# A change to a kernel

A Trainium2 kernel in raw Bass. Each change is traced through the code before it is run; then its result is given, and at the end why.

## The inputs

From the reference program:

~~~python
D_MODEL = 1024
BATCH = 1
SEQ = 512
DEPTH = 1
DEC_BATCH = 8
DEC_SEQ = 8
PAST_LEN = 2048
PAGE_SIZE = 128
MIX_WIDTH = D_MODEL
HEAD_DIM = 64
NSA_HEADS = 8
NSA_KV_HEADS = 2
NSA_GROUP = NSA_HEADS // NSA_KV_HEADS
NSA_WIDTH = NSA_HEADS * HEAD_DIM
KV_WIDTH = NSA_KV_HEADS * HEAD_DIM
CMP_BLOCK = 32
CMP_HIDDEN = 2 * HEAD_DIM
SEL_BLOCK = 64
TOP_N = 16
WINDOW = 512
Q_BLOCK = 128
N_BRANCH = 3
ATTN_SCALE = HEAD_DIM ** -0.5
MLSTM_HEADS = 4
MLSTM_WIDTH = MIX_WIDTH - NSA_WIDTH
MLSTM_DH = MLSTM_WIDTH // MLSTM_HEADS
MLSTM_CONV = 4
MLSTM_CHUNK = 64
D_FF = ((8 * D_MODEL // 3 + 127) // 128) * 128
FFN_CONV = 3
EPS = 1e-6
NEG_INF = -1e30
SEL_PRIORITY = 1e4
IN_SPLITS = (NSA_WIDTH, 2 * KV_WIDTH, 2 * KV_WIDTH, 2 * KV_WIDTH, NSA_HEADS * N_BRANCH,
             MLSTM_WIDTH, MLSTM_WIDTH, MLSTM_WIDTH, MLSTM_HEADS, MLSTM_HEADS)
N_IN = sum(IN_SPLITS)
kernel_name = 'hymba_mlstm_nsa_convffn_step'
~~~

The reference program's inputs, by name, type and shape:

~~~text
x_prompt: float32 [1, 512, 1024]
x_sample: float32 [8, 8, 1024]
cache_cmp: float32 [1, 160, 128, 2, 2, 64]
cache_sel: float32 [1, 160, 128, 2, 2, 64]
state_win: float32 [1, 8, 512, 2, 2, 64]
state_mlstm_C: float32 [1, 8, 4, 128, 128]
state_mlstm_n: float32 [1, 8, 4, 128]
state_mlstm_m: float32 [1, 8, 4]
state_mlstm_conv: float32 [1, 8, 3, 512]
state_ffn_conv: float32 [1, 8, 2, 5632]
page_table: int32 [8, 16]
g_mix: float32 [1, 1024]
w_in: float32 [1, 1024, 2848]
w_out: float32 [1, 1024, 1024]
w_mconv: float32 [1, 4, 512]
b_mconv: float32 [1, 512]
w_mq: float32 [1, 4, 128, 128]
w_mk: float32 [1, 4, 128, 128]
b_ig: float32 [1, 4]
b_fg: float32 [1, 4]
g_mhead: float32 [1, 4, 128]
m_skip: float32 [1, 512]
pe_cmp: float32 [1, 2, 32, 64]
w_cmp1: float32 [1, 2, 2048, 128]
w_cmp2: float32 [1, 2, 128, 64]
g_nsa: float32 [1, 512]
g_ffn: float32 [1, 1024]
w_up: float32 [1, 1024, 5632]
w_fconv: float32 [1, 3, 5632]
w_down: float32 [1, 2816, 1024]
g_final: float32 [1024]
~~~

## The kernel

This version passes the check below. Parts that the changes do not touch are left out, as marked.

~~~python
import concourse.bass as bass
from concourse import mybir
from contextlib import ExitStack
F32 = mybir.dt.float32
I32 = mybir.dt.int32
F32R = mybir.dt.float32r
ALU = mybir.AluOpType
ACT = mybir.ActivationFunctionType
AX = mybir.AxisListType
P = 128
D = 1024
KD = D // P
SEQ = 512
NB, TS = 8, 8
NSMP = NB * TS
T = SEQ + NSMP
TA, TB = 288, 288
UA, UB = 256, 320
SBUF_END = 229375
NTILE = 5
TROWS = [P] * 4 + [NSMP]
PAST, PAGE = 2048, 128
HD, KVH, GRP = 64, 2, 4
HEADS = KVH * GRP
MH = 4
DFF = 2816
NFF = DFF // P
WIN = 512
NIN = 2848
EPS = 1e-6
NEG = -1e30
SCALE = HD ** -0.5
KSCALE = P ** -0.5
# ... lines 34 to 36 left out
SLABF = 2048
WGW = 88
WGF = 744
UPW = 3 + SEQ + NB * (3 + TS)
# ... lines 41 to 43 left out
V_GMIX, V_GFFN, V_GNSA, V_SKIP, V_GHEAD, V_BCONV, V_WCONV, V_PE, V_GFIN = 0, 8, 16, 20, 24, 28, 32, 48, 80
V_ROWS = 88
V_MCS = 88
V_N = V_MCS + 4 * 24
V_COLS = V_N + NB * MH
def hybrid_decoder_layer(nc, A, O):
    ctx = ExitStack()
    with ctx:
# ... lines 52 to 57 left out
        def S(name):
            if name not in made:
                made[name] = ctx.enter_context(nc.semaphore(name))
            return made[name]
        banks = ctx.enter_context(nc.psum_tensor("banks", [P, 8, 512], F32))
        ps = [banks[:, i, :] for i in range(8)]
# ... lines 64 to 70 left out
        ident = sb("ident", [P, P])
        ones = sb("ones", [P, P])
# ... lines 73 to 75 left out
        winmask = sb("winmask", [P, WIN])
        newmask = sb("newmask", [P, TS])
        gsum = sb("gsum", [P, P])
        selh = sb("selh", [MH, MH, P])
        small = sb("small", [P, 8])
        vcol = sb("vcol", [P, V_COLS])
        idx = sb("idx", [P, NB], I32)
# ... lines 83 to 85 left out
        RA, RA_r = sb2("RA", [P, 5248])
        RB, RB_r = sb2("RB", [P, 8192])
        RC, RC_r = sb2("RC", [P, 17412])
# ... lines 89 to 94 left out
        gb = sb("gb", [MH, 2])
# ... lines 96 to 100 left out
        qT = c["qT"].rearrange("p (g t) -> p g t", g=GRP)
        Qbd = c["Qbd"].rearrange("p (b r) -> p b r", b=NB)
        uT = c["uT"][:, 0:MH * UPW].rearrange("p (k t) -> p k t", k=MH)
        oatt = c["uT"][:, 0:NTILE * 512].rearrange("p (i f) -> p i f", i=NTILE)
        ucT = c["ucT"].rearrange("p (k t) -> p k t", k=MH)
        moT = c["moT"].rearrange("p (k t) -> p k t", k=MH)
        kv = c["kv"].rearrange("p (i f) -> p i f", i=NTILE)
        mv = c["mv"].rearrange("p (i h e) -> p i h e", i=NTILE, h=MH)
# ... lines 109 to 114 stand in the diff
        xin_hi, xin_lo = xnT_r[:, :, :], xT_r[:, :, :]
        ss = sb("ss", [P, 2, NTILE])
        b1 = carve(RB, [("", 4 * T), ("vrows", P), ("mcs", MH * P), ("nrows", P),
                        ("wrow", WIN), ("mod", P), ("part", 8), ("newk", 8)])
        vrows, nrows = b1["vrows"], b1["nrows"]
        mcs = b1["mcs"]
# ... lines 121 to 125 left out
        irow, frow = a3["irow"][0:MH, :], a3["frow"][0:MH, :]
        b3 = carve(RB, [("w1c", 2 * 16 * P), ("w2c", 2 * HD), ("wg", WGF)])
        w1c = b3["w1c"].rearrange("p (k c n) -> p k c n", k=2, c=16)
        w2c = b3["w2c"].rearrange("p (k n) -> p k n", k=2)
        wg = b3["wg"][:, 0:KD * WGW].rearrange("p (k n) -> p k n", k=KD)
        wg_lo, wg_hi = RB_r[:, 4224:4224 + WGF], RA_r[:, 2864:2864 + WGF]
        gtT = RA[0:24, 1776:1776 + T]
        raw = [ring[:, q // 2, SLABF * (q % 2):SLABF * (q % 2 + 1)] for q in range(4)]
        raw_lo = [ring_r[:, q // 2, SLABF * (q % 2):SLABF * (q % 2 + 1)] for q in range(4)]
        RAW_OF = [0, 1, 2, 3, 0, 1, 2, 3, 2, 3, 2]
# ... lines 136 to 184 left out
        SLOT_OF = [0, 1, 2, 3, 4, 0, 1, 2]
# ... lines 186 to 245 left out
        w_in = A["w_in"][0].rearrange("(k p) n -> p k n", p=P)
        SLABS = [None, None, 1304, 1560, 512, 768, 1024, 1816, 2072, 2328, 2584]
        jobs = [(n, "q", i) for n in (0, 1) for i in (2 * n, 2 * n + 1)] + [(1, "gates", 0)]
        jobs += [(n, "mu", i) for n in (2, 3) for i in (2 * n - 4, 2 * n - 3)]
        jobs += [(n, "kv", i) for n in (4, 5, 6) for i in range(5)]
        jobs += [(n, "mv", i) for n in (7, 8) for i in range(5)]
# ... lines 252 to 265 stand in the diff
            else:
                nv += 1
            evac.append((na, nv))
        def of_rows(bank, i):
            return bank[:, 0:256] if i < 4 else bank[NSMP:P, 0:256]
# ... lines 271 to 281 left out
        def out_dma(eng, dst, src, slow=False):
            outs[0] += 16
            return eng.dma_start(dst, src, allow_slow_non_contiguous=slow).then_inc(S("stored"), 16)
# ... lines 285 to 293 left out
        def _(pool):
            g = nc.gpsimd
            wrow = b1["wrow"].bitcast(I32).rearrange("p (j q) -> p j q", j=4)
            mod = b1["mod"].bitcast(I32).rearrange("p (q g t) -> p q g t", q=4, g=GRP)
            src = A["page_table"]
# ... lines 299 to 311 stand in the diff
            g.iota(b1["part"].bitcast(I32)[:, 0:1], [[0, 1]], base=0, channel_multiplier=1)
            g.iota(b1["newk"].bitcast(I32), [[1, TS]], base=0, channel_multiplier=0)
            g.iota(mod, [[0, 4], [0, GRP], [1, TS]], base=0, channel_multiplier=0)
            g.iota(wrow, [[1, 4], [4, P]], base=0, channel_multiplier=0).then_inc(S("pool_step"), 1)
            g.memset(uT, 0.0)
            g.memset(Qbd, 0.0).then_inc(S("pool_step"), 1)
# ... lines 318 to 321 left out
            g.memset(selh[:], 1.0).then_inc(S("filled"), 1)
            pool.wait_ge(S("filled"), 2)
# ... lines 324 to 331 left out
            sv = smask[0:NSMP, :].rearrange("p (b t) -> p b t", b=NB)
# ... lines 333 to 335 left out
            g.affine_select(out=gv, in_=gv, compare_op=ALU.is_ge, fill=0.0, base=0,
                            pattern=[[-32, 4], [0, 32]], channel_multiplier=1).then_inc(S("filled"), 1)
            pool.wait_ge(S("filled"), 3)
            g.affine_select(out=sv, in_=sv, compare_op=ALU.is_ge, fill=NEG, base=0,
# ... lines 340 to 345 stand in the diff
            pool.wait_ge(S("ev_act"), evac[kv_job][0])
            pool.wait_ge(S("ev_dve"), evac[kv_job][1])
            for br, (op, os) in enumerate((("cmp_p", "cmp_s"), ("sel_p", "sel_s"), ("win_p", None))):
                out_dma(pool, O[op][0, 0].rearrange("(i p) k h d -> p i (k h d)", p=P), kv[:, 0:4, br * 256:br * 256 + 256])
                if os:
                    out_dma(pool, O[os][0].rearrange("b t k h d -> (b t) (k h d)"), kv[0:NSMP, 4, br * 256:br * 256 + 256])
# ... lines 352 to 358 stand in the diff
            for b in range(2):
                pool.wait_ge(S("job"), slab_last[5 if b == 0 else 10] + 1)
                gather(pool_cmp, b, idx[:, b:b + 1])
            for b in range(2, NB):
# ... lines 363 to 365 left out
            for i in range(4):
                pool.dma_start(ring[8 * i:8 * i + 8, 0, :].rearrange("r (j n) -> r j n", j=16),
                               kv[:, i, 0:256]).then_inc(S("own_in"), 16)
            pool.wait_ge(S("c_packed"), 2 * 9)
            def selected_rows(b):
                g.indirect_dma_start(slots[SLOT_OF[b]], None, pool_sel,
                                     bass.IndirectOffsetOnAxis(ap=idx[:, b:b + 1], axis=0)).then_inc(S(f"sel_in{SLOT_OF[b]}"), 16)
# ... lines 373 to 416 left out
            for u in range(NU):
# ... lines 418 to 422 left out
                if LO_AT <= u < LO_AT + 8:
# ... lines 424 to 426 left out
                    g.tensor_tensor(wlo[:, at], wraw[:, at], wohi[0][:, at].bitcast(F32), ALU.subtract).then_inc(S("wo_lo"), 1)
# ... lines 428 to 438 left out
        def square_sum_pe(pe, n, k):
            pe.wait_ge(S("norm_sq"), KD * (n - 2) + k + 1)
            nc.tensor.matmul(ps[6][:, 0:TA], ones[:], sq[:, k % 2, 0:TA], start=(k == 0), stop=(k == KD - 1))
            nc.tensor.matmul(ps[7][:, 0:TB], ones[:], sq[:, k % 2, TA:T], start=(k == 0),
                             stop=(k == KD - 1)).then_inc(S("norm_summed"), 1)
# ... lines 444 to 456 stand in the diff
                    act.wait_ge(S("job"), slab_last[n - 2] + 1)
# ... lines 458 to 499 stand in the diff
                    k = (n - CONV_JOB - 1) // 2
                    act.wait_ge(S("m_conv"), k + 1)
                    a.activation(ucT[:, k, 0:SEQ], conv[:, k % 2, 0:SEQ], ACT.Silu, bias=vcol[:, V_BCONV + k:V_BCONV + k + 1])
                    a.activation(ucT[:, k, SEQ:T].rearrange("p (b t) -> p b t", b=NB),
                                 conv_sample(k), ACT.Silu,
                                 bias=vcol[:, V_BCONV + k:V_BCONV + k + 1]).then_inc(S("m_uc"), 1)
                if n == GATE_JOB:
                    act.wait_ge(S("gates_dve"), 1)
                    a.activation(r0, r0, ACT.Exp, scale=-1.0).then_inc(S("act_stat"), 1)
                    act.wait_ge(S("act_stat"), 3)
                    a.activation(r0, r0, ACT.Ln, bias=small[0:MH, 3:4]).then_inc(S("act_stat"), 1)
                if n == GATE_JOB + 3:
                    act.wait_ge(S("gates_dve"), 2)
                    a.activation(frow, r3, ACT.Exp, scale=-1.0)
# ... lines 514 to 520 stand in the diff
            def compress_act(b, s, w):
                for kvi in range(2):
                    for f in (1, 3):
# ... lines 524 to 526 left out
                        a.activation(XT[:, f, 0:4 * w], ps[f][:, 0:4 * w], ACT.Copy).then_inc(S("c_xa"), 1)
                    act.wait_ge(S("c_mm"), b * 8 + (4 * kvi + 4 + 4))
                    act.wait_ge(S("c_kc"), b * 2 + (kvi + 1))
                    a.activation(hid[:, s, kvi, 0:w], ps[4 + kvi][:, 0:w], ACT.Silu,
                                 bias=hb[:, kvi:kvi + 1]).then_inc(S("c_hid"), 1)
# ... lines 532 to 535 left out
            def projected_act(h):
# ... lines 537 to 539 left out
                a.activation(mk[:, 0:4, :], ps[4][:, :].rearrange("p (i d) -> p i d", i=4), ACT.Copy,
                             scale=KSCALE).then_inc(S("m_proja"), 1)
            def decays(h):
                act.wait_ge(S("m_e"), h + 1)
                for j in range(4):
                    dg = E[:, EOFF[j]:EOFF[j] + P]
                    a.activation(dg, dg, ACT.Exp)
                    if j < 3:
                        a.activation(E[:, EOFF[j] + P:EOFF[j + 1]], ps[3][:, (j + 1) * P:SEQ], ACT.Exp,
                                     bias=rcol[:, 0, j, h:h + 1])
                a.activation(E[0:NSMP, EW:EW + NSMP], E[0:NSMP, EW:EW + NSMP], ACT.Exp).then_inc(S("m_x"), 1)
            def head_squares(h):
                act.wait_ge(S("m_numd"), h + 1)
                for i in range(NTILE):
                    rows = TROWS[i]
                    last = a.activation(W[0:rows, i * P:(i + 1) * P], hs[0:rows, i, h, 0:P], ACT.Square,
                                        accum_out=s2[0:rows, 4 * i + h:4 * i + h + 1])
# ... lines 557 to 582 left out
            def exp_cmp(p):
                act.wait_ge(S("s_cb"), p + 1)
                for b2 in range(2):
                    r = slice(64 * b2, 64 * b2 + 64)
                    last = a.activation(pcd[r, r], ps[7][r, 16:80], ACT.Exp, bias=cols[p % 2][r, 0:1], scale=SCALE,
                                        accum_out=cols[p % 2][r, 1:2])
# ... lines 589 to 740 left out
            def squares(s, mn):
                act.wait_ge(S("d_turned"), mn)
                act.wait_ge(S("d_sq"), mn)
                for i in range(NTILE):
                    rows = TROWS[i]
                    src = ps[4 + s][:, i * P:(i + 1) * P] if i < 4 else ps[6 + s][0:rows, 0:P]
                    dst = sqs[:, i, :] if i < 4 else vc_s[0:rows, 0, :]
# ... lines 748 to 756 left out
            def last_rows(n, tiles):
                act.wait_ge(S("d_turned"), KD + n)
                act.wait_ge(S("d_sq"), KD + n)
                for i in tiles:
                    rows = TROWS[i]
                    src = ps[5 - n][:, i * P:(i + 1) * P] if i < 4 else ps[7][0:rows, 0:P]
                    dst = sqs[:, i, :] if i < 4 else vc_s[0:rows, 0, :]
# ... lines 764 to 767 left out
                a.activation(at, at, ACT.Sqrt, bias=small[:, 0:1], scale=1.0 / D).then_inc(S("root"), 1)
                act.wait_ge(S("y_sum"), 2 * n + 2)
                i = (0, 3)[n]
                a.activation(ytok[:, i, :], ytok[:, i, :], ACT.Copy, scale=yrt[:, i:i + 1]).then_inc(S("y_act"), 1)
            squares(0, 7)
            last_rows(0, (0, 1))
            last_rows(1, (2, 3, 4))
        @block.tensor
# ... lines 776 to 819 stand in the diff
                        hi, lo = slab_piece(sl, k), raw_lo[RAW_OF[sl]][:, 256 * k:256 * (k + 1)]
                    xh, xl = xin_hi[:, k, :], xin_lo[:, k, :]
                    for z, (w, x) in enumerate(((hi, xh), (hi, xl), (lo, xh))):
# ... lines 823 to 825 left out
                            last = t.matmul(bank[:, 0:256], x[:, at:at + P], w, **on)
                        else:
                            c = w if kind == "gates" else w[:, (i % 2) * P:(i % 2 + 1) * P]
# ... lines 829 to 834 stand in the diff
                        last = t.transpose(ps[5][0:TROWS[r], 24 * r:24 * r + 24], gtT[:, r * P:r * P + TROWS[r]], ident[0:24, 0:24])
                    last.then_inc(S("x_turned"), 1)
            pe.wait_ge(S("ev_act"), evac[-1][0])
            pe.wait_ge(S("ev_dve"), evac[-1][1])
            pe.wait_ge(S("w1_in"), 4 * 16)
            pe.wait_ge(S("setup_dve"), 3)
# ... lines 841 to 843 left out
            last.then_inc(S("cols_made"), 1)
# ... lines 845 to 903 left out
            pe.wait_ge(S("c_hid"), 2 + 2 * 9)
            pe.wait_ge(S("c_kcd"), 2 + 2 * 9)
            pe.wait_ge(S("m_rcol"), 1)
# ... lines 907 to 913 stand in the diff
                    at = (kind * NTILE + i) * MH
                    t.transpose(ps[7][0:TROWS[i], at:at + MH], row[:, i * P:i * P + TROWS[i]], ident[0:MH, 0:MH])
            t.transpose(ps[7][0:NB, 60:64], r2[:, TS - 1:NSMP:TS], ident[0:MH, 0:MH]).then_inc(S("m_cols"), 1)
# ... lines 917 to 1344 left out
            t.transpose(ps[7][0:NSMP, 0:P], hst[:, 1, SEQ:T], ident[:]).then_inc(S("d_turned"), 1)
        @block.vector
        def _(dve):
            v = nc.vector
            links = [0]
            def link(ins):
# ... lines 1351 to 1401 stand in the diff
                wc = V_WCONV + k
                cv = conv[:, k % 2, :]
                link(v.tensor_scalar(cv, uT[:, k, 0:CVW], vcol[:, wc:wc + 1], None, ALU.mult))
# ... lines 1405 to 1417 left out
            starts = slice(SEQ, T, TS)
            def gate_rows():
                v.memset(restart, 1.0)
# ... lines 1421 to 1426 stand in the diff
                dve.wait_ge(S("act_stat"), 4)
                link(v.scalar_tensor_tensor(out=frow, in0=frow, scalar=0.0, in1=r0, op0=ALU.min, op1=ALU.subtract))
                link(v.tensor_tensor_scan(r1, restart, frow, 0.0, ALU.mult, ALU.add))
# ... lines 1430 to 1437 left out
                v.tensor_tensor(r0[:, SEQ:T].rearrange("p (b t) -> p b t", b=NB),
                                irow[:, SEQ:T].rearrange("p (b t) -> p b t", b=NB),
                                negm[:, :, TS - 1:TS].to_broadcast([MH, NB, TS]), ALU.add)
# ... lines 1441 to 1479 stand in the diff
                    cu = (n - CONV_JOB) // 2
                    at = jobs.index((2 + cu // 2, "mu", cu))
                    dve.wait_ge(S("ev_act"), evac[at][0])
                    dve.wait_ge(S("ev_dve"), evac[at][1])
                    convolve(cu)
# ... lines 1485 to 1491 stand in the diff
            dve.wait_ge(S("w1_in"), 4 * 16)
            for cc in range(16):
                for kvi in range(2):
# ... lines 1495 to 1502 left out
            last.then_inc(S("setup_dve"), 1)
            dve.sem_inc(S("c_xd"), 2)
            dve.sem_inc(S("c_kcd"), 2)
            def pack(b, slot, kvi, rows):
                src = ring[0:rows, slot, :].rearrange("p (j k h d) -> p j k h d", j=16, k=2, h=2)
                dst = packed[0:rows, kvi, :].rearrange("p (h j d) -> p h j d", h=2, j=16)
# ... lines 1509 to 1963 left out
            def last_sum(n):
# ... lines 1965 to 1967 left out
                at, src = ((slice(0, UA), ps[2][:, 0:UA]), (slice(UA, T), ps[3][:, 0:UB]))[n]
                v.tensor_tensor(hst[:, 1, at], xT[:, KD - 1, at], src, ALU.add).then_inc(S("d_add"), 1)
            def last_rows(n, tiles):
# ... lines 1971 to 1980 left out
                v.tensor_reduce(yrt[:, here], ssy[:, here, :], AX.X, ALU.add).then_inc(S("y_sum"), 1)
                dve.wait_ge(S("root"), n + MH + 3)
                v.reciprocal(yrt[:, here], yrt[:, here]).then_inc(S("y_sum"), 1)
# ... lines 1984 to 1991 left out
            last_rows(0, (0, 1))
            last_sum(1)
            last_rows(1, (2, 3, 4))
# ... lines 1995 to 2003 stand in the diff
            sp.dma_start(vrows[V_SKIP:V_SKIP + 4, :], A["m_skip"][0].rearrange("(k p) -> k p", p=P)).then_inc(S("vec_in"), 16)
            sp.dma_start(vrows[V_GHEAD:V_GHEAD + 4, :], A["g_mhead"][0]).then_inc(S("vec_in"), 16)
            sp.dma_start(vrows[V_BCONV:V_BCONV + 4, :], A["b_mconv"][0].rearrange("(k p) -> k p", p=P)).then_inc(S("vec_in"), 16)
            sp.dma_start(vrows[V_WCONV:V_WCONV + 16, :], A["w_mconv"][0].rearrange("j (k p) -> (j k) p", p=P)).then_inc(S("vec_in"), 16)
            sp.dma_start(vrows[V_PE:V_PE + 32, :], A["pe_cmp"][0].rearrange("k (c two) d -> (k c) (two d)", two=2)).then_inc(S("vec_in"), 16)
            sp.dma_start(vrows[V_GFIN:V_GFIN + 8, :], A["g_final"].rearrange("(k p) -> k p", p=P)).then_inc(S("vec_in"), 16)
            sp.dma_start(mcs[0:24, :], A["state_mlstm_conv"][0].rearrange("b j f -> (b j) f")).then_inc(S("vec_in"), 16)
            sp.dma_start(nrows[0:32, :], A["state_mlstm_n"][0].rearrange("b h d -> (b h) d")).then_inc(S("vec_in"), 16)
# ... lines 2012 to 2033 stand in the diff
            sp.dma_start(xsp, x_raw.rearrange("p k t -> p (k t)")).then_inc(S("rows_moved"), 16)
            sp.wait_ge(S("setup_dve"), 2)
            for k in range(2):
                sp.dma_start(w1c[:, k, :, :], A["w_cmp1"][0, k].rearrange("(c p) n -> p c n", p=P)).then_inc(S("w1_in"), 16)
                sp.dma_start(w2c[:, k, :], A["w_cmp2"][0, k]).then_inc(S("w1_in"), 16)
            for n in range(4, 11):
                sp.wait_ge(S("job"), slab_last[max(m for m in range(n) if RAW_OF[m] == RAW_OF[n])] + 1)
                slab(n)
            sp.wait_ge(S("job"), slab_last[9] + 1)
            for w, name in enumerate(("w_mq", "w_mk")):
                sp.dma_start(wqk[:, w, :, :], A[name][0].rearrange("h d e -> d h e")).then_inc(S("wqk_in"), 16)
# ... lines 2045 to 2084 left out
            def out_slab(n):
                dst = ring[:, n, :].rearrange("p (k n) -> p k n", k=KD)
# ... lines 2087 to 2173 left out
~~~

## The check

Each version is built for the chip and then run in the instruction-level simulator with its race detector on. The run must end, and the outputs must be finite and agree with the reference within bounds. A version can fail by a data race, a semaphore race, a deadlock, NaN or inf, wrong values, a read of memory that it has not written, or a refusal by the build. The simulator fills memory that was never written with NaN and refuses most reads of bytes that still belong to an earlier tile.

## Change 1, to the kernel above

~~~diff
--- before.py
+++ after.py
@@ -109,6 +109,7 @@
         a1 = carve(RA, [("xtok", NTILE * D)])
         xtok = a1["xtok"].rearrange("p (i f) -> p i f", i=NTILE)
         xs = RC[:, 5380:5380 + NTILE * D].rearrange("p (i f) -> p i f", i=NTILE)
+        rstd_b, diag = RC[:, 16408:16408 + T], RA[:, 0:640].rearrange("p (i n) -> p i n", i=NTILE)
         xsp = nc.dram_tensor("xsp", (P, KD * T), F32, kind="Internal").ap()
         x_raw = RC[:, 11524:11524 + KD * T].rearrange("p (k t) -> p k t", k=KD)
         xsmp = RC[:, 10500:10500 + KD * NSMP].rearrange("p (k t) -> p k t", k=KD)
@@ -252,14 +253,17 @@
         jobs += [(n, "mo", i) for n in (9, 10) for i in (2 * n - 18, 2 * n - 17)]
         slab_last = [max(n for n, j in enumerate(jobs) if j[0] == s) for s in range(11)]
         slab_first = [min(n for n, j in enumerate(jobs) if j[0] == s) for s in range(11)]
+        MV_JOB = jobs.index((7, "mv", 0))
+        RAW_BANK = [2, 5, 6, 7]
+        TURNED = [1, 2, 3, 5, 6, 7, 8, 9]
+        XHI = [1, 2, 3, 5, 6, 7, 8, 9]
+        XLO = [1, 2, 4, 6, 7, 8, 9, 10]
         SPLIT_AT = {slab_first[n - 1] + (2 if jobs[slab_first[n - 1]][1] in ("kv", "mv") else 0): n for n in range(2, 11)}
         evac, na, nv = [], 0, 0
         for _, kind, i in jobs:
-            if kind in ("q", "mu"):
+            if kind == "mo":
                 na, nv = na + 1, nv + 1
-            elif kind == "mo":
-                na += 1
-            elif kind == "gates":
+            elif kind in ("q", "mu", "gates"):
                 nv += 1
             elif i % 2:
                 na += 1
@@ -299,13 +303,13 @@
             for b in range(NB):
                 pool.dma_start(idx[:, b:b + 1], bass.AP(src.tensor, src.offset + 16 * b, [[1, 16], [0, 8], [1, 1]]),
                                allow_slow_non_contiguous=True).then_inc(S("idx_in"), 16)
-            g.memset(ident[:], 0.0)
-            g.memset(b3["wg"], 0.0)
             g.memset(small[:, 0:1], EPS)
             g.memset(small[:, 2:3], 0.0)
             g.memset(ss[:], 1.0)
             g.memset(small[:, 3:5], 1.0)
+            g.memset(ident[:], 0.0)
             g.memset(ones[:], 1.0).then_inc(S("filled"), 1)
+            g.memset(b3["wg"], 0.0)
             pool.wait_ge(S("filled"), 1)
             g.affine_select(out=ident[:], in_=ident[:], compare_op=ALU.not_equal, fill=1.0, base=0,
                             pattern=[[-1, P]], channel_multiplier=1).then_inc(S("pool_step"), 1)
@@ -340,6 +344,13 @@
                             pattern=[[TS, NB], [1, TS]], channel_multiplier=-1)
             g.affine_select(out=gv, in_=gv, compare_op=ALU.is_ge, fill=0.0, base=31,
                             pattern=[[32, 4], [0, 32]], channel_multiplier=-1).then_inc(S("pool_step"), 1)
+            pool.wait_ge(S("x_turned"), KD + 1)
+            pool.wait_ge(S("x_scaled"), 1)
+            for i in range(NTILE):
+                rows = TROWS[i]
+                last = g.tensor_tensor(diag[0:rows, i, 0:rows], ident[0:rows, 0:rows],
+                                       ss[0:rows, 1, i:i + 1].to_broadcast([rows, rows]), ALU.mult)
+            last.then_inc(S("pool_step"), 1)
             pool.wait_ge(S("rows_moved"), 16)
             g.memset(mv[:, :, :, P:P + 1], 1.0).then_inc(S("pool_step"), 1)
             kv_job = [n for n, j in enumerate(jobs) if j[1] == "kv"][-1]
@@ -352,7 +363,7 @@
             for b in range(NB):
                 out_dma(pool, O["win_s"][0, b, WIN - TS:WIN].rearrange("t k h d -> t (k h d)"),
                         kv[b * TS:(b + 1) * TS, 4, 512:768])
-            pool.wait_ge(S("setup_dve"), 1)
+            pool.wait_ge(S("setup_dve"), 2)
             def gather(pool_rows, slot, col):
                 g.indirect_dma_start(ring[:, slot, :], None, pool_rows,
                                      bass.IndirectOffsetOnAxis(ap=col, axis=0)).then_inc(S(f"rows_in{slot}"), 16)
@@ -444,13 +455,18 @@
         @block.scalar
         def _(act):
             a = nc.scalar
+            def row_squares(i):
+                return a.activation(xs[:, i, :], xtok[:, i, :], ACT.Square, accum_out=ss[:, 0, i:i + 1])
+            def turned_hi(k):
+                act.wait_ge(S("x_turned"), TURNED[k])
+                a.activation(xin_hi[:, k, 0:SEQ], ps[RAW_BANK[k % 4]][:, :], ACT.Copy,
+                             scale=vcol[:, V_GMIX + k:V_GMIX + k + 1]).then_inc(S("xn_act"), 1)
             act.wait_ge(S("filled"), 1)
-            act.wait_ge(S("x_in"), 5 * 16)
-            for i in range(NTILE):
-                last = a.activation(xs[0:TROWS[i], i, :], xtok[0:TROWS[i], i, :], ACT.Square, accum_out=ss[0:TROWS[i], 0, i:i + 1])
-            last.then_inc(S("act_stat"), 1)
-            act.wait_ge(S("act_stat"), 1)
-            a.activation(ss[:, 1, :], ss[:, 0, :], ACT.Sqrt, bias=small[:, 0:1], scale=1.0 / D).then_inc(S("act_stat"), 1)
+            a.activation(small[0:1, 6:7], small[0:1, 3:4], ACT.Sqrt)
+            act.wait_ge(S("vec_in"), 16)
+            row_squares(0)
+            act.wait_ge(S("wg_in"), 16)
+            row_squares(1)
             def split_hi(n):
                 act.wait_ge(S(f"raw_in{RAW_OF[n]}"), raw_count[n])
                 if n >= 2:
@@ -458,42 +474,52 @@
                 for k0, m, where in slab_hi[n % 2]:
                     last = a.activation(where, raw[RAW_OF[n]][:, 256 * k0:256 * (k0 + m)], ACT.Copy)
                 last.then_inc(S("w_hi"), 1)
+            act.wait_ge(S("setup_dve"), 1)
+            turned_hi(0)
+            act.wait_ge(S("x_in"), 3 * 16)
+            row_squares(2)
+            turned_hi(1)
+            row_squares(3)
+            turned_hi(2)
+            act.wait_ge(S("xn_dve"), 3)
+            a.activation(xin_hi[:, :, SEQ:T], xsmp, ACT.Copy).then_inc(S("xn_act"), 1)
+            turned_hi(3)
             split_hi(0)
-            act.wait_ge(S("setup_dve"), 2)
-            for k in range(KD):
-                act.wait_ge(S("x_turned"), KD + k + 1)
-                a.activation(xin_hi[:, k, 0:SEQ], ps[1 + k % 4][:, :], ACT.Copy,
-                             scale=vcol[:, V_GMIX + k:V_GMIX + k + 1]).then_inc(S("xn_act"), 1)
-            act.wait_ge(S("xn_dve"), KD + 1)
-            a.activation(xin_hi[:, :, SEQ:T], xsmp, ACT.Copy).then_inc(S("xn_act"), 1)
-            act.wait_ge(S("wg_in"), 48)
+            turned_hi(4)
+            act.wait_ge(S("smp_in"), 2 * 16)
+            row_squares(4).then_inc(S("act_stat"), 1)
+            act.wait_ge(S("act_stat"), 1)
+            a.activation(ss[:, 1, :], ss[:, 0, :], ACT.Sqrt, bias=small[:, 0:1], scale=1.0 / D).then_inc(S("act_stat"), 1)
+            for k in range(5, KD):
+                turned_hi(k)
+            split_hi(1)
+            act.wait_ge(S("x_turned"), KD + 2)
+            a.activation(rstd_b[:, 0:SEQ], ps[4][:, :], ACT.Copy)
+            a.activation(rstd_b[:, SEQ:T], ps[1][:, 0:NSMP], ACT.Copy).then_inc(S("xn_act"), 1)
+            act.wait_ge(S("wg_in"), 4 * 16)
             a.activation(wg_hi, b3["wg"], ACT.Copy).then_inc(S("w_hi"), 1)
-            split_hi(1)
             act.wait_ge(S("pool_step"), 3)
-            act.wait_ge(S("rows_moved"), 16)
             for n, (_, kind, i) in enumerate(jobs):
-                bank, rest = ps[n % 3][:, 0:TA], ps[3 + n % 2][:, 0:TB]
                 rows = TROWS[i]
-                if kind in ("q", "mu", "mo") or (kind in ("kv", "mv") and i % 2):
+                by = ss[0:rows, 1, i:i + 1]
+                if n == MV_JOB:
+                    act.wait_ge(S("rows_moved"), 16)
+                if kind in ("kv", "mv") and i % 2:
                     act.wait_ge(S("job"), n + 1)
-                if kind == "q":
-                    a.activation(qT[:, i, 0:TA], bank, ACT.Copy).then_inc(S("ev_act"), 1)
-                elif kind == "mu":
-                    a.activation(uT[:, i, 3:3 + TA], bank, ACT.Copy).then_inc(S("ev_act"), 1)
-                elif kind == "mo":
-                    a.activation(moT[:, i, 0:TA], bank, ACT.Sigmoid)
-                    a.activation(moT[:, i, TA:T], rest, ACT.Sigmoid).then_inc(S("ev_act"), 1)
+                if kind == "mo":
+                    act.wait_ge(S("ev_dve"), evac[n][1])
+                    a.activation(moT[:, i, :], moT[:, i, :], ACT.Sigmoid).then_inc(S("ev_act"), 1)
                 elif kind == "kv" and i % 2:
                     at = 256 * (jobs[n][0] - 4)
-                    a.activation(kv[0:rows, i, at:at + 256], of_rows(ps[n % 3], i), ACT.Copy).then_inc(S("ev_act"), 1)
+                    a.activation(kv[0:rows, i, at:at + 256], of_rows(ps[n % 3], i), ACT.Copy, scale=by).then_inc(S("ev_act"), 1)
                 elif kind == "mv" and i % 2:
                     h0 = 2 * (jobs[n][0] - 7)
                     a.activation(mv[0:rows, i, h0:h0 + 2, 0:P], of_rows(ps[n % 3], i).rearrange("p (h e) -> p h e", h=2),
-                                 ACT.Copy).then_inc(S("ev_act"), 1)
+                                 ACT.Copy, scale=by).then_inc(S("ev_act"), 1)
                 if n in SPLIT_AT:
                     split_hi(SPLIT_AT[n])
                 if n == GT_JOB + 1:
-                    act.wait_ge(S("x_turned"), 2 * KD + 1)
+                    act.wait_ge(S("x_turned"), KD + 3)
                     a.activation(gsig[:, 0:4, :], ps[5][:, 0:96].rearrange("p (i n) -> p i n", i=4), ACT.Sigmoid)
                     a.activation(gsig[0:NSMP, 4, :], ps[5][0:NSMP, 96:120], ACT.Sigmoid)
                 if n in range(CONV_JOB + 1, CONV_JOB + 1 + 2 * MH, 2):
@@ -514,7 +540,7 @@
                     a.activation(r0, r0, ACT.Exp)
                     a.activation(r2[:, 0:NSMP], r2[:, 0:NSMP], ACT.Exp).then_inc(S("m_rows"), 1)
             act.sem_inc(S("c_xa"), 2)
-            act.wait_ge(S("cols_made"), 2)
+            act.wait_ge(S("cols_made"), 3)
             a.activation(hb[:, 0:1], ps[5][:, 0:1], ACT.Copy)
             a.activation(hb[:, 1:2], ps[5][:, 1:2], ACT.Copy).then_inc(S("c_hid"), 2)
             act.wait_ge(S("c_hid"), 2)
@@ -776,44 +802,62 @@
         def _(pe):
             t = nc.tensor
             pe.wait_ge(S("pool_step"), 1)
-            pe.wait_ge(S("x_in"), 5 * 16)
-            def turn_tokens(src, k, smp):
-                for i in range(4):
-                    t.transpose(ps[1 + k % 4][:, i * P:(i + 1) * P], src[:, i, k * P:(k + 1) * P], ident[:])
-                return t.transpose(smp[:, k * NSMP:(k + 1) * NSMP], src[0:NSMP, 4, k * P:(k + 1) * P], ident[0:NSMP, 0:NSMP])
+            pe.wait_ge(S("x_in"), 3 * 16)
+            t.transpose(ps[0][:, 0:KD], vrows[V_GMIX:V_GMIX + KD, :], ident[0:KD, 0:KD]).then_inc(S("cols_made"), 1)
+            pe.wait_ge(S("vec_in"), 16)
+            pe.wait_ge(S("wg_in"), 16)
             for k in range(KD):
                 if k >= 4:
-                    pe.wait_ge(S("x_dve"), k - 3)
-                turn_tokens(xtok, k, ps[5]).then_inc(S("x_turned"), 1)
-            pe.wait_ge(S("vec_in"), 14 * 16)
-            t.transpose(ps[0][:, 0:V_ROWS], vrows[0:V_ROWS, :], ident[0:V_ROWS, 0:V_ROWS])
-            for k in range(MH):
-                t.transpose(ps[0][:, V_MCS + 24 * k:V_MCS + 24 * k + 24], mcs[0:24, k * P:(k + 1) * P], ident[0:24, 0:24])
-            t.transpose(ps[0][:, V_N:V_N + 32], nrows[0:32, :], ident[0:32, 0:32]).then_inc(S("cols_made"), 1)
-            pe.wait_ge(S("x_dve"), KD + 1)
-            pe.wait_ge(S("x_scaled"), 1)
-            for k in range(KD):
-                if k >= 4:
-                    pe.wait_ge(S("xn_dve"), k - 3)
-                turn_tokens(xs, k, ps[6]).then_inc(S("x_turned"), 1)
-            pe.wait_ge(S("setup_dve"), 2)
+                    pe.wait_ge(S("xn_dve"), XLO[k - 4])
+                for i in range(4):
+                    last = t.transpose(ps[RAW_BANK[k % 4]][:, i * P:(i + 1) * P], xtok[:, i, k * P:(k + 1) * P], ident[:])
+                last.then_inc(S("x_turned"), 1)
+                if k == 2:
+                    pe.wait_ge(S("smp_in"), 2 * 16)
+                    for q in range(KD):
+                        last = t.transpose(ps[1][:, q * NSMP:(q + 1) * NSMP], xtok[0:NSMP, 4, q * P:(q + 1) * P],
+                                           ident[0:NSMP, 0:NSMP])
+                    last.then_inc(S("x_turned"), 1)
+            pe.wait_ge(S("setup_dve"), 1)
+            def row_scales():
+                pe.wait_ge(S("pool_step"), 5)
+                pe.wait_ge(S("x_dve"), 3)
+                for i in range(4):
+                    t.matmul(ps[4][:, i * P:(i + 1) * P], ones[:], diag[:, i, :], start=True, stop=True)
+                t.matmul(ps[1][:, 0:NSMP], ones[0:NSMP, :], diag[0:NSMP, 4, 0:NSMP], start=True,
+                         stop=True).then_inc(S("x_turned"), 1)
+            def other_cols():
+                pe.wait_ge(S("vec_in"), 14 * 16)
+                pe.wait_ge(S("x_dve"), KD + 1)
+                t.transpose(ps[7][:, 0:V_ROWS], vrows[0:V_ROWS, :], ident[0:V_ROWS, 0:V_ROWS])
+                for k in range(MH):
+                    t.transpose(ps[7][:, V_MCS + 24 * k:V_MCS + 24 * k + 24], mcs[0:24, k * P:(k + 1) * P], ident[0:24, 0:24])
+                t.transpose(ps[7][:, V_N:V_N + 32], nrows[0:32, :], ident[0:32, 0:32]).then_inc(S("cols_made"), 1)
             def slab_piece(n, k):
                 for k0, m, where in slab_hi[n % 2]:
                     if k0 <= k < k0 + m:
                         return where[:, 256 * (k - k0):256 * (k - k0 + 1)]
-            pe.wait_ge(S("xn_act"), KD + 1)
-            pe.wait_ge(S("xn_dve"), KD + 2)
             for n, (sl, kind, i) in enumerate(jobs):
                 if n >= 2 and evac[n - 2][0]:
                     pe.wait_ge(S("ev_act"), evac[n - 2][0])
                 if n >= 2 and evac[n - 2][1]:
                     pe.wait_ge(S("ev_dve"), evac[n - 2][1])
                 if kind == "gates":
-                    pe.wait_ge(S("w_lo"), 2)
+                    pe.wait_ge(S("w_lo"), 3)
                 elif n == slab_first[sl]:
-                    pe.wait_ge(S("w_lo"), sl + (2 if sl else 1))
+                    pe.wait_ge(S("w_lo"), sl + (2 if sl > 1 else 1))
+                if n == 0:
+                    pe.wait_ge(S("xn_dve"), 5)
+                if n == 1:
+                    pe.wait_ge(S("xn_act"), KD + 2)
+                if n == 2:
+                    pe.wait_ge(S("x_dve"), 6)
                 bank, smp = ps[n % 3], ps[3 + n % 2]
                 for k in range(KD):
+                    if n == 0:
+                        pe.wait_ge(S("xn_dve"), XLO[k])
+                    if n == 0 and k == KD - 1:
+                        row_scales()
                     if kind == "gates":
                         hi, lo = (w[:, WGW * k:WGW * k + P] for w in (wg_hi, wg_lo))
                     else:
@@ -829,6 +873,8 @@
                             t.matmul(bank[:, 0:TA], c, x[:, 0:TA], **on)
                             last = t.matmul(smp[:, 0:TB], c, x[:, TA:T], **on)
                 last.then_inc(S("job"), 1)
+                if n == 2:
+                    other_cols()
                 if n == GT_JOB + 1:
                     pe.wait_ge(S("ev_dve"), evac[jobs.index((1, "gates", 0))][1])
                     for r in range(NTILE):
@@ -907,7 +953,7 @@
             for k in range(MH):
                 last = t.transpose(ps[5][0:27, k * P:(k + 1) * P], mcg[:, k, :], ident[:])
             last.then_inc(S("m_cols"), 1)
-            pe.wait_ge(S("pool_step"), 5)
+            pe.wait_ge(S("pool_step"), 6)
             pe.wait_ge(S("m_rows"), 1)
             for kind, row in enumerate((irow, frow, r0)):
                 for i in range(NTILE):
@@ -1351,51 +1397,60 @@
                 links[0] += 1
                 ins.then_inc(S("v_link"), 1)
                 dve.wait_ge(S("v_link"), links[0])
-            dve.wait_ge(S("pool_step"), 2)
-            dve.wait_ge(S("idx_in"), NB * 16)
-            part = b1["part"].bitcast(I32)
-            link(v.tensor_scalar(part[:, 1:2], part[:, 0:1], 7, None, ALU.bitwise_and))
-            link(v.tensor_copy(small[:, 1:2], part[:, 1:2]))
-            v.tensor_scalar(idx[:], idx[:], 8.0, small[:, 1:2], ALU.mult, ALU.add).then_inc(S("setup_dve"), 1)
-            v.tensor_scalar(winmask[:], b1["wrow"].bitcast(I32), small[:, 1:2], NEG, ALU.is_le, ALU.mult)
-            v.tensor_scalar(newmask[:], b1["newk"].bitcast(I32), small[:, 1:2], NEG, ALU.is_gt, ALU.mult)
-            for k in range(KD):
-                dve.wait_ge(S("x_turned"), k + 1)
-                v.tensor_copy(x_raw[:, k, 0:SEQ], ps[1 + k % 4][:, :]).then_inc(S("x_dve"), 1)
-            v.tensor_copy(x_raw[:, :, SEQ:T], ps[5][:, :].rearrange("p (k t) -> p k t", k=KD)).then_inc(S("x_dve"), 1)
-            dve.wait_ge(S("act_stat"), 2)
-            link(v.reciprocal(ss[:, 1, :], ss[:, 1, :]))
-            for i in range(NTILE):
-                rows = TROWS[i]
-                last = v.tensor_scalar(xs[0:rows, i, :], xtok[0:rows, i, :], ss[0:rows, 1, i:i + 1], None, ALU.mult)
-            last.then_inc(S("x_scaled"), 1)
-            dve.wait_ge(S("pool_step"), 4)
-            v.scalar_tensor_tensor(out=gsum[:], in0=b1["mod"].bitcast(I32), scalar=small[:, 1:2], in1=gsum[:],
-                                   op0=ALU.is_equal, op1=ALU.mult)
+            def other_setup():
+                dve.wait_ge(S("pool_step"), 4)
+                dve.wait_ge(S("idx_in"), NB * 16)
+                part = b1["part"].bitcast(I32)
+                link(v.tensor_scalar(part[:, 1:2], part[:, 0:1], 7, None, ALU.bitwise_and))
+                link(v.tensor_copy(small[:, 1:2], part[:, 1:2]))
+                v.tensor_scalar(idx[:], idx[:], 8.0, small[:, 1:2], ALU.mult, ALU.add)
+                v.tensor_scalar(winmask[:], b1["wrow"].bitcast(I32), small[:, 1:2], NEG, ALU.is_le, ALU.mult)
+                v.tensor_scalar(newmask[:], b1["newk"].bitcast(I32), small[:, 1:2], NEG, ALU.is_gt, ALU.mult)
+                v.scalar_tensor_tensor(out=gsum[:], in0=b1["mod"].bitcast(I32), scalar=small[:, 1:2], in1=gsum[:],
+                                       op0=ALU.is_equal, op1=ALU.mult)
+                dve.wait_ge(S("cols_made"), 2)
+                v.tensor_copy(vcol[:, KD:V_COLS], ps[7][:, KD:V_COLS]).then_inc(S("setup_dve"), 1)
+                dve.wait_ge(S("setup_dve"), 2)
+            def turned_raw(k):
+                dve.wait_ge(S("x_turned"), TURNED[k])
+                v.tensor_copy(x_raw[:, k, 0:SEQ], ps[RAW_BANK[k % 4]][:, :]).then_inc(S("x_dve"), 1)
+            def turned_lo(k):
+                dve.wait_ge(S("xn_act"), XHI[k])
+                v.scalar_tensor_tensor(out=xin_lo[:, k, 0:SEQ], in0=ps[RAW_BANK[k % 4]][:, :],
+                                       scalar=vcol[:, V_GMIX + k:V_GMIX + k + 1], in1=xin_hi[:, k, 0:SEQ].bitcast(F32),
+                                       op0=ALU.mult, op1=ALU.subtract).then_inc(S("xn_dve"), 1)
             dve.wait_ge(S("cols_made"), 1)
-            v.tensor_copy(vcol[:], ps[0][:, 0:V_COLS]).then_inc(S("setup_dve"), 1)
-            dve.wait_ge(S("setup_dve"), 2)
+            v.tensor_copy(vcol[:, 0:KD], ps[0][:, 0:KD]).then_inc(S("setup_dve"), 1)
+            dve.wait_ge(S("setup_dve"), 1)
             def split_lo(n):
-                dve.wait_ge(S("w_hi"), n + (2 if n else 1))
+                dve.wait_ge(S("w_hi"), n + (2 if n > 1 else 1))
                 for k0, m, where in slab_hi[n % 2]:
                     c = slice(256 * k0, 256 * (k0 + m))
                     last = v.tensor_tensor(raw_lo[RAW_OF[n]][:, c], raw[RAW_OF[n]][:, c], where.bitcast(F32), ALU.subtract)
                 last.then_inc(S("w_lo"), 1)
+            turned_raw(0)
+            turned_lo(0)
+            turned_raw(1)
+            turned_lo(1)
+            dve.wait_ge(S("x_turned"), 4)
+            v.tensor_tensor(xsmp, ps[1][:, :].rearrange("p (k t) -> p k t", k=KD),
+                            vcol[:, V_GMIX:V_GMIX + KD].unsqueeze(2).to_broadcast([P, KD, NSMP]), ALU.mult).then_inc(S("xn_dve"), 1)
+            v.tensor_copy(x_raw[:, :, SEQ:T], ps[1][:, :].rearrange("p (k t) -> p k t", k=KD)).then_inc(S("x_dve"), 1)
+            turned_raw(2)
+            turned_lo(2)
+            dve.wait_ge(S("xn_act"), 4)
+            dve.wait_ge(S("xn_dve"), 3)
+            v.tensor_tensor(xin_lo[:, :, SEQ:T], xsmp, xin_hi[:, :, SEQ:T].bitcast(F32), ALU.subtract).then_inc(S("xn_dve"), 1)
+            turned_raw(3)
+            turned_lo(3)
             split_lo(0)
-            for k in range(KD):
-                dve.wait_ge(S("xn_act"), k + 1)
-                v.scalar_tensor_tensor(out=xin_lo[:, k, 0:SEQ], in0=ps[1 + k % 4][:, :], scalar=vcol[:, V_GMIX + k:V_GMIX + k + 1],
-                                       in1=xin_hi[:, k, 0:SEQ].bitcast(F32), op0=ALU.mult, op1=ALU.subtract).then_inc(S("xn_dve"), 1)
-            dve.wait_ge(S("x_turned"), 2 * KD)
-            v.tensor_tensor(xsmp, ps[6][:, :].rearrange("p (k t) -> p k t", k=KD),
-                            vcol[:, V_GMIX:V_GMIX + KD].unsqueeze(2).to_broadcast([P, KD, NSMP]), ALU.mult).then_inc(S("xn_dve"), 1)
-            dve.wait_ge(S("xn_act"), KD + 1)
-            dve.wait_ge(S("xn_dve"), KD + 1)
-            v.tensor_tensor(xin_lo[:, :, SEQ:T], xsmp, xin_hi[:, :, SEQ:T].bitcast(F32), ALU.subtract).then_inc(S("xn_dve"), 1)
-            dve.wait_ge(S("w_hi"), 2)
-            v.tensor_tensor(wg_lo, b3["wg"], wg_hi.bitcast(F32), ALU.subtract).then_inc(S("w_lo"), 1)
+            turned_lo(4)
+            dve.wait_ge(S("act_stat"), 2)
+            v.reciprocal(ss[:, 1, :], ss[:, 1, :]).then_inc(S("x_scaled"), 1)
+            for k in range(5, KD):
+                turned_lo(k)
+            turned_raw(4)
             split_lo(1)
-            dve.wait_ge(S("rows_moved"), 16)
             def convolve(k):
                 if k >= 2:
                     dve.wait_ge(S("m_uc"), k - 1)
@@ -1421,6 +1476,7 @@
                 link(v.memset(down, 0.0))
                 v.memset(restart[:, starts], 0.0)
                 v.memset(down[:, starts], NEG)
+                v.tensor_scalar(irow, irow, gb[:, 0:1], None, ALU.add)
                 link(v.tensor_scalar(frow, frow, gb[:, 1:2], None, ALU.add))
                 v.scalar_tensor_tensor(out=r0, in0=frow, scalar=-1.0, in1=frow, op0=ALU.mult, op1=ALU.max).then_inc(S("gates_dve"), 1)
             def gate_maxima():
@@ -1441,39 +1497,58 @@
                 v.tensor_tensor(r2[:, 0:NSMP].rearrange("p (b t) -> p b t", b=NB), negm,
                                 m0[:, :].unsqueeze(2).to_broadcast([MH, NB, TS]), ALU.add).then_inc(S("gates_dve"), 1)
             dve.wait_ge(S("pool_step"), 3)
+            dve.wait_ge(S("xn_act"), KD + 2)
+            dve.wait_ge(S("x_scaled"), 1)
             for n, (_, kind, i) in enumerate(jobs):
                 bank, smp = ps[n % 3], ps[3 + n % 2]
                 rows = TROWS[i]
-                if kind in ("q", "mu", "gates") or (kind in ("kv", "mv") and i % 2 == 0):
+                if n == MV_JOB:
+                    dve.wait_ge(S("rows_moved"), 16)
+                if kind in ("q", "mu", "mo", "gates") or (kind in ("kv", "mv") and i % 2 == 0):
                     dve.wait_ge(S("job"), n + 1)
+                smp_b = rstd_b[:, SEQ:T].rearrange("p (b t) -> p b t", b=NB)
                 if kind == "q":
                     sv = smp[:, TB - NSMP:TB]
-                    v.tensor_copy(qT[:, i, TA:T], smp[:, 0:TB])
+                    v.tensor_tensor(qT[:, i, 0:TA], bank[:, 0:TA], rstd_b[:, 0:TA], ALU.mult)
+                    v.tensor_tensor(qT[:, i, TA:T], smp[:, 0:TB], rstd_b[:, TA:T], ALU.mult)
                     for h in range(KVH):
-                        last = v.tensor_copy(Qbd[64 * h:64 * h + 64, :, h * 32 + i * TS:h * 32 + i * TS + TS],
-                                             sv[64 * h:64 * h + 64, :].rearrange("p (b t) -> p b t", b=NB))
+                        at = slice(64 * h, 64 * h + 64)
+                        last = v.tensor_tensor(Qbd[at, :, h * 32 + i * TS:h * 32 + i * TS + TS],
+                                               sv[at, :].rearrange("p (b t) -> p b t", b=NB), smp_b[at], ALU.mult)
                     last.then_inc(S("ev_dve"), 1)
                 elif kind == "mu":
                     uv = uT[:, i, 3 + SEQ:UPW].rearrange("p (b t) -> p b t", b=NB)
                     v.tensor_copy(uv[:, :, 0:3],
                                   vcol[:, V_MCS + 24 * i:V_MCS + 24 * i + 24].rearrange("p (b j) -> p b j", b=NB))
-                    v.tensor_copy(uT[:, i, 3 + TA:3 + SEQ], smp[:, 0:SEQ - TA])
-                    v.tensor_copy(uv[:, :, 3:3 + TS],
-                                  smp[:, TB - NSMP:TB].rearrange("p (b t) -> p b t", b=NB)).then_inc(S("ev_dve"), 1)
+                    v.tensor_tensor(uT[:, i, 3:3 + TA], bank[:, 0:TA], rstd_b[:, 0:TA], ALU.mult)
+                    v.tensor_tensor(uT[:, i, 3 + TA:3 + SEQ], smp[:, 0:SEQ - TA], rstd_b[:, TA:SEQ], ALU.mult)
+                    v.tensor_tensor(uv[:, :, 3:3 + TS], smp[:, TB - NSMP:TB].rearrange("p (b t) -> p b t", b=NB), smp_b,
+                                    ALU.mult).then_inc(S("ev_dve"), 1)
+                elif kind == "mo":
+                    v.tensor_tensor(moT[:, i, 0:TA], bank[:, 0:TA], rstd_b[:, 0:TA], ALU.mult)
+                    v.tensor_tensor(moT[:, i, TA:T], smp[:, 0:TB], rstd_b[:, TA:T], ALU.mult).then_inc(S("ev_dve"), 1)
                 elif kind == "gates":
-                    v.tensor_scalar(irow[:, 0:TA], bank[0:MH, 0:TA], gb[:, 0:1], None, ALU.add)
-                    v.tensor_scalar(irow[:, TA:T], smp[0:MH, 0:TB], gb[:, 0:1], None, ALU.add)
-                    v.tensor_copy(frow[:, 0:TA], bank[32:32 + MH, 0:TA])
-                    v.tensor_copy(frow[:, TA:T], smp[32:32 + MH, 0:TB])
-                    v.tensor_copy(gtT[:, 0:TA], bank[64:88, 0:TA])
-                    v.tensor_copy(gtT[:, TA:T], smp[64:88, 0:TB]).then_inc(S("ev_dve"), 1)
-                elif kind == "kv" and i % 2 == 0:
-                    at = 256 * (jobs[n][0] - 4)
-                    v.tensor_copy(kv[0:rows, i, at:at + 256], of_rows(bank, i)).then_inc(S("ev_dve"), 1)
-                elif kind == "mv" and i % 2 == 0:
-                    h0 = 2 * (jobs[n][0] - 7)
-                    v.tensor_copy(mv[0:rows, i, h0:h0 + 2, 0:P],
-                                  of_rows(bank, i).rearrange("p (h e) -> p h e", h=2)).then_inc(S("ev_dve"), 1)
+                    for at, dst in ((slice(0, MH), irow), (slice(32, 32 + MH), frow), (slice(64, 88), gtT)):
+                        v.tensor_tensor(dst[:, 0:TA], bank[at, 0:TA], rstd_b[at, 0:TA], ALU.mult)
+                        last = v.tensor_tensor(dst[:, TA:T], smp[at, 0:TB], rstd_b[at, TA:T], ALU.mult)
+                    last.then_inc(S("ev_dve"), 1)
+                elif kind in ("kv", "mv") and i % 2 == 0:
+                    src = of_rows(bank, i)
+                    by = ss[0:rows, 1, i:i + 1] if i < 4 else ss[NSMP:P, 1, i:i + 1]
+                    if kind == "kv":
+                        at = 256 * (jobs[n][0] - 4)
+                        v.tensor_scalar(kv[0:rows, i, at:at + 256], src, by, None, ALU.mult).then_inc(S("ev_dve"), 1)
+                    else:
+                        h0 = 2 * (jobs[n][0] - 7)
+                        v.tensor_scalar(mv[0:rows, i, h0:h0 + 2, 0:P], src.rearrange("p (h e) -> p h e", h=2), by, None,
+                                        ALU.mult).then_inc(S("ev_dve"), 1)
+                if n == 0:
+                    for k in range(5, KD):
+                        turned_raw(k)
+                    dve.wait_ge(S("w_hi"), 3)
+                    v.tensor_tensor(wg_lo, b3["wg"], wg_hi.bitcast(F32), ALU.subtract).then_inc(S("w_lo"), 1)
+                if n == 1:
+                    other_setup()
                 if n in SPLIT_AT:
                     split_lo(SPLIT_AT[n])
                 if n in range(CONV_JOB, CONV_JOB + 2 * MH, 2):
@@ -1485,7 +1560,7 @@
                 if n == CONV_JOB + 2 * MH:
                     conv_state()
                 if n == GATE_JOB:
-                    dve.wait_ge(S("x_turned"), 2 * KD + 1)
+                    dve.wait_ge(S("x_turned"), KD + 3)
                     gate_rows()
                 if n == GATE_JOB + 1:
                     gate_maxima()
@@ -1995,9 +2070,31 @@
         @block.sync
         def _(sp):
             for i in range(4):
-                sp.dma_start(xtok[:, i, :], A["x_prompt"][0, i * P:(i + 1) * P, :]).then_inc(S("x_in"), 16)
-            sp.dma_start(xtok[0:NSMP, 4, :], A["x_sample"].rearrange("b t f -> (b t) f")).then_inc(S("x_in"), 16)
-            sp.dma_start(vrows[V_GMIX:V_GMIX + 8, :], A["g_mix"][0].rearrange("(k p) -> k p", p=P)).then_inc(S("vec_in"), 16)
+                sp.dma_start(xtok[:, i, :], A["x_prompt"][0, i * P:(i + 1) * P, :])\
+                    .then_inc(S(("vec_in", "wg_in", "x_in", "x_in")[i]), 16)
+                if i == 0:
+                    sp.dma_start(vrows[V_GMIX:V_GMIX + 8, :], A["g_mix"][0].rearrange("(k p) -> k p", p=P)).then_inc(S("x_in"), 16)
+            for r in range(2):
+                sp.dma_start(xtok[NSMP * r:NSMP * (r + 1), 4, :], A["x_sample"].rearrange("b t f -> (b t) f"))\
+                    .then_inc(S("smp_in"), 16)
+            def slab(n):
+                dst = raw[RAW_OF[n]].rearrange("p (k n) -> p k n", k=KD)
+                if n < 2:
+                    dq = dst.rearrange("p k (g h d) -> p k g h d", g=2, h=KVH)
+                    for h in range(KVH):
+                        for g in range(2):
+                            at = (h * GRP + 2 * n + g) * HD
+                            sp.dma_start(dq[:, :, g, h, :], w_in[:, :, at:at + HD]).then_inc(S(f"raw_in{RAW_OF[n]}"), 16)
+                    return
+                sp.dma_start(dst, w_in[:, :, SLABS[n]:SLABS[n] + 256]).then_inc(S(f"raw_in{RAW_OF[n]}"), 16)
+            slab(0)
+            slab(1)
+            sp.wait_ge(S("vec_in"), 16)
+            sp.wait_ge(S("wg_in"), 16)
+            sp.wait_ge(S("pool_step"), 1)
+            sp.dma_start(wg[:, :, 0:MH], w_in[:, :, 2840:2844]).then_inc(S("wg_in"), 16)
+            sp.dma_start(wg[:, :, 32:32 + MH], w_in[:, :, 2844:2848]).then_inc(S("wg_in"), 16)
+            sp.dma_start(wg[:, :, 64:88], w_in[:, :, 1280:1304]).then_inc(S("wg_in"), 16)
             sp.dma_start(vrows[V_GFFN:V_GFFN + 8, :], A["g_ffn"][0].rearrange("(k p) -> k p", p=P)).then_inc(S("vec_in"), 16)
             sp.dma_start(vrows[V_GNSA:V_GNSA + 4, :].rearrange("g (h d) -> g h d", h=KVH),
                          A["g_nsa"][0].rearrange("(h g d) -> g h d", h=KVH, g=GRP)).then_inc(S("vec_in"), 16)
@@ -2012,22 +2109,6 @@
             sp.dma_start(gb[:, 0:1], A["b_ig"].rearrange("a h -> h a"), allow_slow_non_contiguous=True).then_inc(S("vec_in"), 16)
             sp.dma_start(gb[:, 1:2], A["b_fg"].rearrange("a h -> h a"), allow_slow_non_contiguous=True).then_inc(S("vec_in"), 16)
             sp.dma_start(m0[:, :], A["state_mlstm_m"][0].rearrange("b h -> h b"), allow_slow_non_contiguous=True).then_inc(S("vec_in"), 16)
-            def slab(n):
-                dst = raw[RAW_OF[n]].rearrange("p (k n) -> p k n", k=KD)
-                if n < 2:
-                    dq = dst.rearrange("p k (g h d) -> p k g h d", g=2, h=KVH)
-                    for h in range(KVH):
-                        for g in range(2):
-                            at = (h * GRP + 2 * n + g) * HD
-                            sp.dma_start(dq[:, :, g, h, :], w_in[:, :, at:at + HD]).then_inc(S(f"raw_in{RAW_OF[n]}"), 16)
-                    return
-                sp.dma_start(dst, w_in[:, :, SLABS[n]:SLABS[n] + 256]).then_inc(S(f"raw_in{RAW_OF[n]}"), 16)
-            slab(0)
-            sp.wait_ge(S("filled"), 1)
-            sp.dma_start(wg[:, :, 0:MH], w_in[:, :, 2840:2844]).then_inc(S("wg_in"), 16)
-            sp.dma_start(wg[:, :, 32:32 + MH], w_in[:, :, 2844:2848]).then_inc(S("wg_in"), 16)
-            sp.dma_start(wg[:, :, 64:88], w_in[:, :, 1280:1304]).then_inc(S("wg_in"), 16)
-            slab(1)
             slab(2)
             slab(3)
             sp.wait_ge(S("x_dve"), KD + 1)
~~~

### Trace

1. The diff in order.
- Names: `rstd_b` at RC 16408:16984, `diag` at RA 0:640, `MV_JOB`, `RAW_BANK`, `TURNED`, `XHI`, `XLO`. `evac` now counts q, mu and gates on Vector only, and mo on both engines.
- Pool: `ident` and `wg` memsets reordered; new `diag` product; one more `pool_step`; idx wait now `setup_dve` 2.
- Scalar: squares per tile, `turned_hi`, `rstd_b` copy, evacuations scaled by `ss`, in-place Sigmoid on `moT`.
- PE: a single turn of raw x through banks 2, 5, 6, 7 and 1; `row_scales` into banks 4 and 1; `other_cols` into bank 7.
- Vector: `other_setup`, `turned_raw`, `turned_lo`, evacuations multiplied by `rstd_b`, `irow` bias moved.
- Sync: x tiles signal `vec_in`, `wg_in`, `x_in`; samples loaded twice on `smp_in`; slabs 0 and 1 issued earlier.

2. DMA counts. Tile 0 raises `vec_in`, tile 1 `wg_in`; tiles 2 and 3 plus g_mix raise `x_in` to 48. Can another DMA meet `vec_in` 16? Sync waits `vec_in` 16 and `wg_in` 16 before any other increment of either, so no. The later `vec_in` loads that PE's wait counts are ffn, nsa, skip, ghead, bconv, wconv, pe, gfin, mcs, nrows, two gb and m0: 13, plus tile 0 gives 14, as PE waits. `wg_in` ends at 64, which Scalar awaits as `4 * 16`. `smp_in` gives 32, and both halves of xtok tile 4 are loaded, so `row_squares(4)` over 128 rows reads written bytes.

3. `wg` memset against its DMA. Sync waits `pool_step` 1, carried by the `ident` affine_select issued after the memset. Each Pool core works through its instructions in order, and the increment needs all eight cores, so the memset has landed.

4. Turn counters. `x_turned`: k0, k1, k2 make 1, 2, 3; samples 4; k3 to k7 make 5 to 9. TURNED matches. `xn_act`: hi0..hi2 = 1..3, sample copy 4, hi3..hi7 = 5..9, `rstd_b` 10 = KD+2. XHI matches. `xn_dve`: lo0 1, lo1 2, xsmp 3, lo2 4, sample lo 5, lo3 6, lo4..lo7 = 7..10. XLO matches. `x_dve`: raw0, raw1, samples 3, raw2 4, raw3 5, raw4 6, raw5..7 = 9.

5. Bank reuse. PE k=4 rewrites bank 2 after `XLO[0]` = 1; Vector's `turned_raw(0)` and Scalar's hi0 both precede lo0. k=7 waits 6, which is lo3. Job 2 uses banks 2 and 3 and waits `x_dve` 6, which is raw4's read of bank 2. Job 0 uses banks 0 and 3, after `setup_dve` 1 has emptied bank 0. `row_scales` overwrites bank 1 after `x_dve` 3, the last sample read. Job 1 uses banks 1 and 4 after `xn_act` 10. `other_cols` uses bank 7 after `x_dve` 9, which includes raw7. The later turns in bank 5 come after that same PE wait.

6. Are there two readers of one bank at once? `turned_hi(0)` on Scalar and `turned_raw(0)` on Vector both start from `setup_dve` 1 and `x_turned` 1, both read bank 2, and neither waits for the other. The Trainium skill's PSUM page says two engines reading one bank and quadrant together collide, reads against reads included. On silicon this is a hazard. As a data race it is read against read of unchanged bytes, so no value depends on their order. Whether the simulator's detector reports it is not settled by the printed lines; it stays an open risk.

7. Cycle across engines. Vector: lo3, `split_lo(0)` (needs `w_hi` 1, which Scalar gives after hi3), lo4, then `act_stat` 2, which follows hi4 and the samples. `x_scaled` follows. Pool needs `x_turned` 9 and `x_scaled` 1, then gives `pool_step` 5. PE in job 0 at k=7 waits `xn_dve` 10, then `pool_step` 5, and gives `x_turned` 10. Scalar then copies `rstd_b`, and Vector's job loop waits `xn_act` 10. raw5..7 follow job 0's evacuation. PE waits for them only after job 2, so nothing circles.

8. Split counters. `w_hi`: slab 0, slab 1, wg = 3, then slab n = n+2. `w_lo` has the same order, since `wg_lo` comes after job 0 and slab 2 after that. Gates wait 3, slab 1 waits 2, slab 2 waits 4. These agree.

9. `pool_step`: ident 1, wrow 2, Qbd 3, gv 4, diag 5, mv 6; the late PE wait moved to 6. `setup_dve`: 1, 2, then 3 later. The Sync load of `w1c` waits 2, after `wrow`, `mod`, `part` and the turned rows were consumed. `cols_made`: 1, 2, 3; Scalar's `hb` wait is 3. GT turn raises `x_turned` to 11 = KD+3, matching both waits.

10. `diag` overlays xtok tile 0. Pool writes after `x_turned` 9 (all turns) and `x_scaled` (all squares), so the readers are done. `wg_hi` in RA comes after `x_turned` 10.

11. The `rows_moved` wait moves to `MV_JOB`. Which buffers lie on `x_raw` at 11524:16132? The carve of `c` is left out. Sizes fit: ucT or moT 2304 plus kv 3840 from 5380 end at 11524; another 2304 plus mv 2580 end at 16408, just where `rstd_b` starts. Pool's memset of mv also waits `rows_moved`. With moT in that tail, mo comes after mv and is covered; the order itself is not printed. `slab_hi` is also unseen.

12. Values and legality. Scaling after the product commutes with the token scale: `rstd_b` for column layouts, `ss` per row for kv and mv, rows 64:128 for tile 4, which hold the repeated samples. `gate_rows` adds the `irow` bias after the product. Each Vector product has one PSUM input and one SBUF input, starting at the same partition. Conv now waits `ev_act` for 0, which is met at once. The mo Sigmoid waits `ev_dve` for its own job.

13. Weighing. All printed counters, overlays and bank rewrites are ordered. The riskiest new access is `diag` over xtok, closed by `pool.wait_ge(S("x_turned"), KD + 1)` with `x_scaled`. Remaining doubt lies on the simultaneous reads of a bank in step 6 and on the unseen carve. The forecast is a pass, with B as the next most likely outcome.

Verdict before the run: it passes the check (chance of passing: 66 in 100).

### Result

The version failed with a data race.

~~~text
PsumBankConflict: PSUM bank conflict (core 0): Activation READ(banks) and the earlier DVE READ(banks) both use PSUM bank 2, partitions 0-31, and nothing orders them: the earlier instruction is DVE instruction #2 and engine Activation is only synchronized with DVE instructions through #1.
Prior Instruction I-6489 : DVE TensorCopy wait:S[x_turned]>=1 out=[dt.float32@RC_set+11524:[[17412, 128], [1, 512]]] in=[dt.float32@banks_set+1024:[[4096, 128], [1, 512]]]  update:S[x_dve]++1
Current Instruction I-454 : ACT Activation wait:S[x_turned]>=1 out=[dt.float32r@xnT_r_50_set:[[4608, 128], [1, 512]]] in=[dt.float32@banks_set+1024:[[4096, 128], [1, 512]], 0, dt.float32@vcol_set:[[216, 128], [1, 1]], 0] func=ActivationFunctionType.Copy  update:S[xn_act]++1
~~~

## Trying a fix

Step 6 found it: I-454 is turned_hi(0), I-6489 turned_raw(0); both read bank 2 after x_turned 1, and Activation is synchronized with Vector only through #1. Turns 1 to 3 share the slip. turned_raw has to wait XHI[k]; one line there covers every turn.

~~~diff
--- before.py
+++ after.py
@@ -1413,5 +1413,5 @@
                 dve.wait_ge(S("setup_dve"), 2)
             def turned_raw(k):
-                dve.wait_ge(S("x_turned"), TURNED[k])
+                dve.wait_ge(S("xn_act"), XHI[k])
                 v.tensor_copy(x_raw[:, k, 0:SEQ], ps[RAW_BANK[k % 4]][:, :]).then_inc(S("x_dve"), 1)
             def turned_lo(k):
~~~

turned_hi(k) waits for PE and raises xn_act to XHI[k], so the raw copy follows both the transposes and Activation's read. No cycle appears: hi0 to hi2 await no raw copy, and hi3 awaits only the sample product, xn_dve 3, whose predecessors are turns 0 and 1. All counts stay. Later raw copies already came after their hi reads. The left-out carve around x_raw and rstd_b remains the main doubt. Chance of passing: 80 in 100.

The patched version passed the check.

The pass confirms that the wait on `XHI[k]` closes the reported conflict, and that no further fault was hidden behind it in this check; the patched version was not run on a chip. The patch cures the fault. In turns 0 to 3 the raw copy now follows Scalar's read of the same bank; the overlap that this removes was the fault itself. A wait on `x_dve` in `turned_hi` for those turns was another place to mend.

## Why change 1 failed

The Trainium skill's PSUM page gives the rule: two engines must not touch one bank and quadrant at once, reads against reads included. Where the reads overlap, a chip reports `PSUM_COLLISION`, status 1004, and colliding readers mostly get wrong data. Before the change Vector alone read the raw turns, and in the separate scaled turns Scalar's read preceded Vector's through `xn_act`.

The trace in hindsight. Step 6 found the pair and named the rule, then discounted it: "As a data race it is read against read of unchanged bytes, so no value depends on their order." The page cited two sentences earlier has colliding readers mostly get wrong data. The waits `TURNED[k]` on both engines, with no `xn_act` wait in `turned_raw`, showed the fault before the run. Step 13 then forecast a pass with this hazard still open, and named `diag` over xtok the riskiest access, which it was not.

Step 5 tested bank reuse by PE and did not pair the two readers. The patched version passed, so the unseen carve of step 11 hid no fault that the check reports.

To carry over. When a change gives a PSUM bank a second reading engine, check that wherever both touch the same quadrant, a wait, direct or through other engines, puts one read after the other has completed; a shared wait on the producer alone leaves the two reads free to collide.
